# A change to a kernel

A Trainium2 kernel in raw Bass. Each change is traced through the code before it is run; then its result is given, and at the end why.

## The inputs

From the reference program:

~~~python
D_MODEL = 1024
BATCH = 1
SEQ = 512
DEPTH = 2
GRID_W = 64
CTX_LEN = 256
EPS = 1e-6
ATTN_Q_BLOCK = 128
NA_HEADS = 4
NA_HEAD_DIM = 64
NA_WIN_H = 8
NA_WIN_W = 16
NA_WIDTH = NA_HEADS * NA_HEAD_DIM
MLA_HEADS = 4
MLA_Q_RANK = 256
MLA_KV_RANK = 128
MLA_NOPE_DIM = 64
MLA_ROPE_DIM = 32
MLA_V_DIM = 64
MLA_WIDTH = MLA_HEADS * MLA_V_DIM
ROPE_THETA = 10000.0
GLA_HEADS = 4
GLA_DK = 64
GLA_DV = 128
GLA_KW = GLA_HEADS * GLA_DK
GLA_VW = GLA_HEADS * GLA_DV
GLA_GATE_RANK = 16
GLA_TAU = 16.0
GLA_CHUNK = 64
N_BRANCH = 3
N_EXPERTS = 16
EXPERT_FF = 1024
EC_CAPACITY = 2
IN_SIZES = (NA_WIDTH, NA_WIDTH, NA_WIDTH,
            MLA_Q_RANK, MLA_KV_RANK, MLA_ROPE_DIM,
            GLA_KW, GLA_KW, GLA_VW, GLA_GATE_RANK, GLA_GATE_RANK, GLA_VW,
            D_MODEL, D_MODEL, D_MODEL)
D_IN = sum(IN_SIZES)
kernel_name = 'hybrid_na_mla_gla_ec_diffusion_block'
_drawn_inputs = setup_inputs
def setup_inputs(seed: int = 0) -> dict:
    key = jax.random.key(seed)
    ks = iter(jax.random.split(key, 32))
    def nrm(shape, std):
        return jax.random.normal(next(ks), shape, jnp.float32) * std
    def gain(shape):
        return 1.0 + nrm(shape, 0.02)
    D = D_MODEL
    return {
        'x': nrm((BATCH, SEQ, D), 1.0),
        'c': nrm((BATCH, D), 1.0),
        'ctx': nrm((BATCH, CTX_LEN, D), 1.0),
        'c_ctx': nrm((D,), 1.0),
        'ada_w': nrm((DEPTH, D, 6 * D), 0.5 * D ** -0.5),
        'ada_b': nrm((DEPTH, 6 * D), 0.01),
        'norm1': gain((DEPTH, D)),
        'norm2': gain((DEPTH, D)),
        'w_in': nrm((DEPTH, D, D_IN), D ** -0.5),
        'na_rpb': nrm((DEPTH, NA_HEADS, 2 * NA_WIN_H - 1, 2 * NA_WIN_W - 1), 0.1),
        'mla_q_norm': gain((DEPTH, MLA_Q_RANK)),
        'mla_w_uq': nrm((DEPTH, MLA_Q_RANK, MLA_HEADS * (MLA_NOPE_DIM + MLA_ROPE_DIM)), MLA_Q_RANK ** -0.5),
        'mla_kv_norm': gain((DEPTH, MLA_KV_RANK)),
        'mla_w_ukv': nrm((DEPTH, MLA_KV_RANK, MLA_HEADS * (MLA_NOPE_DIM + MLA_V_DIM)), MLA_KV_RANK ** -0.5),
        'gla_w_af': nrm((DEPTH, GLA_GATE_RANK, GLA_KW), GLA_GATE_RANK ** -0.5),
        'gla_b_af': 1.0 + nrm((DEPTH, GLA_KW), 0.5),
        'gla_w_ab': nrm((DEPTH, GLA_GATE_RANK, GLA_KW), GLA_GATE_RANK ** -0.5),
        'gla_b_ab': 1.0 + nrm((DEPTH, GLA_KW), 0.5),
        'gla_o_norm': gain((DEPTH, GLA_DV)),
        'w_br_a': nrm((DEPTH, NA_WIDTH, D), NA_WIDTH ** -0.5),
        'w_br_b': nrm((DEPTH, MLA_WIDTH, D), MLA_WIDTH ** -0.5),
        'w_br_c': nrm((DEPTH, GLA_VW, D), GLA_VW ** -0.5),
        'w_out': nrm((DEPTH, D, D), D ** -0.5),
        'moe_router': nrm((DEPTH, D, N_EXPERTS), D ** -0.5),
        'moe_w_gate': nrm((DEPTH, N_EXPERTS, D, EXPERT_FF), D ** -0.5),
        'moe_w_up': nrm((DEPTH, N_EXPERTS, D, EXPERT_FF), D ** -0.5),
        'moe_w_down': nrm((DEPTH, N_EXPERTS, EXPERT_FF, D), EXPERT_FF ** -0.5),
        'final_norm': gain((D,)),
    }
def setup_inputs(seed=0):
    import zlib
    import numpy as np
    out = dict(_drawn_inputs(seed))
    spreads = {}
    factors = {'ada_b': 4.844,
     'norm1': 7.158,
     'norm2': 6.112,
     'na_rpb': 8.0,
     'mla_q_norm': 8.0,
     'mla_kv_norm': 8.0,
     'gla_o_norm': 8.0,
     'final_norm': 3.116}
    for name, (base, spread) in spreads.items():
        noise = np.random.default_rng([zlib.crc32(name.encode()), seed]).standard_normal(out[name].shape)
        drawn = base * np.exp(spread * noise) if base else spread * noise
        out[name] = __import__('jax').numpy.asarray(drawn.astype(out[name].dtype))
    for name, factor in factors.items():
        out[name] = (out[name] * factor).astype(out[name].dtype)
    return out
~~~

## The kernel

This version passes the check below. Parts that the changes do not touch are left out, as marked.

~~~python
from contextlib import ExitStack
import numpy as np
# ... lines 3 to 8 stand in the diff
P = 128
D = 1024
KD = D // P
SEQ, CTX = 512, 256
TOK = SEQ + CTX
NT = TOK // P
CT = CTX // P
# ... lines 16 to 24 left out
C = 64
NCH = TOK // C
RANK = 16
# ... lines 28 to 33 stand in the diff
O_NAQK, O_NAV, O_DQ, O_DKV = 0, 512, 768, 1024
O_GQK, O_GV, O_GA, O_OG, O_M = 1184, 1696, 2208, 2240, 2752
DMLA = QR + KVR + ROPE
K_ID, K_TRI, K_IOTA, K_WIN, K_COS, K_SIN, K_ONE = 0, 128, 384, 448, 512, 640, 768
K_ALL = 896
LAT, CX = slice(CTX, TOK), slice(0, CTX)
# ... lines 40 to 55 left out
        for half, pos in enumerate((tok // GRID_W, tok % GRID_W)):
# ... lines 57 to 63 left out
def hybrid_kernel(nc, a, out):
    ctx = ExitStack()
    with ctx:
        def sb(name, shape):
            return ctx.enter_context(nc.sbuf_tensor(name, shape, F32))
        def sem(name):
            return ctx.enter_context(nc.semaphore(name))
        def sems(name):
            return [sem(f"{name}{l}") for l in range(DEPTH)]
        KB = 256
        x_sb = sb("x_sb", [P, NT, D])
# ... lines 75 to 81 stand in the diff
        modT = sb("modT", [P, 48, 2])
        scl = sb("scl", [P, 2, KD, 2])
        router = sb("router", [P, KD, E])
        st = sb("st", [P, 64])
        stm = sb("stm", [P, 4, 8])
        mst = sb("mst", [P, 4, 12])
        top8 = sb("top8", [P, 2, 8])
        turn_s = sb("turn_s", [P, 2, NT, GE])
        hTf = hT[:, :, :].rearrange("p a b -> p (a b)")
        oTf = oT[:, :, :].rearrange("p a b -> p (a b)")
        ringf = ring[:, :, :].rearrange("p a b -> p (a b)")
        def carve(flat, kb, *dims):
            n = int(np.prod(dims))
            v = flat[:, int(kb * KB):int(kb * KB) + n]
            if len(dims) == 1:
                return v
            names = "abcd"[:len(dims)]
            return v.rearrange(f"p ({' '.join(names)}) -> p {' '.join(names)}",
                               **{c: d for c, d in zip(names, dims)})
        ar = arena[:, :]
        ident = cst[:, K_ID:K_ID + P]
# ... lines 103 to 105 left out
        ones = cst[:, K_ONE:K_ONE + P]
        xn1 = carve(ar, 0, NT, D)
        xn2 = carve(oTf, 0, NT, D)
# ... lines 109 to 141 left out
        qT, kT = carve(ar, 0, H, TOK), carve(ar, 32, H, TOK)
        mv = carve(ar, 12, NT, H, DH)
        prob = carve(ar, 78, 2, TOK)
        probT = carve(ar, 84, 2, NT, P)
        o_tok = carve(ar, 90, NT, 256)
        yT = carve(ar, 0, KD, TOK)
        w_br = carve(ar, 24, KD, D)
# ... lines 149 to 163 stand in the diff
        selT_l, selT_c = carve(ringf, 21, 2, SEQ), carve(ringf, 25, CTX)
        gate5 = carve(ringf, 26, D)
        aff = sb("aff", [P, NT, E])
        slot = sb("slot", [P, NT, E])
        fin_row = carve(ar, 0, D)
        fin = carve(ar, 4, SEQ // P, D)
        ps = [ctx.enter_context(nc.psum_tensor(f"ps{i}", [P, 512], F32)) for i in range(8)]
        rpb_scratch = [nc.dram_tensor(f"rpb_scratch{l}", [H * 15, PADW], F32, kind="Internal").ap()
# ... lines 172 to 244 left out
        m_up, m_sig, m_ok = sem("m_up"), sem("m_sig"), sem("m_ok")
        diag_ok, grow_up, grow_ok = sem("diag_ok"), sem("grow_up"), sem("grow_ok")
        y_up, y_ok = sem("y_up"), sem("y_ok")
# ... lines 248 to 259 stand in the diff
        started = sem("started")
        NJ = [sum(len(v) for v in projections(l).values()) for l in range(DEPTH)]
        NSEG = [len(segments(l)) for l in range(DEPTH)]
        NQ = [len(q_tiles(l)) for l in range(DEPTH)]
        UNITS = [H * n for n in NQ]
        NORMS = [n for l in range(DEPTH) for n in (NT, NQ[l])] + [SEQ // P]
# ... lines 266 to 272 left out
        def tile(t):
            return slice(t * P, (t + 1) * P)
# ... lines 275 to 284 left out
        def before(name, l):
            if name in ATTENTION:
                return sum(ATTENTION[name](i // 2) for i in range(l))
            return sum(COUNTS[name](i) if callable(COUNTS[name]) else COUNTS[name] for i in range(l))
        ATTENTION = {n: lambda l: UNITS[l] for n in ("s_up", "s_max", "s_exp", "p_up", "p_dve", "o_up", "o_ok")}
        ATTENTION |= {"p_act": lambda l: H * (NT - CT), "oT_up": lambda l: NQ[l], "oT_ok": lambda l: NQ[l]}
        TURNS = E // GE
        COUNTS = {
# ... lines 293 to 295 left out
            "z_up": 8, "z_act": 8, "z_dve": 8, "sp_ok": 4, "g_scan": 4, "g_exp": 8, "ke_ok": 4, "ke_up": 8, "ke_tok_ok": 8,
            "kv_up": 2 * KV_STEPS, "state_ok": 2 * KV_STEPS, "go_copied": lambda l: 2 * NQ[l],
            "mla_n": NT, "mlaT_up": lambda l: 2 * NSEG[l] + 2, "mlaT_ok": lambda l: 2 * NSEG[l] + 2,
# ... lines 299 to 306 stand in the diff
                                  "mla_root", "lg_up", "aff_exp", "aff_sh", "aff_ok", "affT_up", "top_ok", "slot_up",
                                  "slot_ok")}
        COUNTS |= {n: lambda l: UNITS[l] for n in ("a_up", "a_ok", "go_up")}
        COUNTS |= {n: lambda l: NQ[l] for n in ("go_ok", "goT_up", "goT_ok", "og_silu", "go_ms", "go_root")}
        COUNTS |= {n: lambda l: 24 * NSEG[l] for n in ("m_up", "m_sig", "m_ok")}
# ... lines 312 to 314 left out
        def _(sp):
            sp.dma_start(cst[:, :], a["constants"]).then_inc(cst_in, 16)
            sp.dma_start(x_sb[:, 0:CT, :], a["ctx"][0].rearrange("(t p) d -> p t d", p=P)).then_inc(x_in, 16)
            sp.dma_start(x_sb[:, CT:NT, :], a["x"][0].rearrange("(t p) d -> p t d", p=P)).then_inc(x_in, 16)
            def slot_read(l, i):
                kind, what = ring_loads(l)[i]
                if kind == "ada":
                    sp.wait_ge(ada_used, 12 * l + i + 1)
                elif kind == "m":
                    sp.wait_ge(m_up, before("m_up", l) + 3 * NSEG[l] * (what + 1))
# ... lines 325 to 340 stand in the diff
                    if i >= 2:
                        slot_read(l, i - 2)
                    if l and i == 0:
                        sp.wait_ge(x_ok, before("x_ok", l - 1) + moe_done(l - 1))
# ... lines 345 to 353 left out
                sp.wait_ge(y_ok, before("y_ok", l) + 2 * NQ[l])
                expert_loads(l, 0, True)
                with sp.Fori(1, TURNS) as g:
                    expert_loads(l, g, False)
            sp.wait_ge(fin_ok, SEQ // P)
            sp.dma_start(out[0].rearrange("(t p) d -> p t d", p=P), fin).then_inc(stored, 16)
# ... lines 360 to 366 stand in the diff
                rows = ((R_AB, 48, a["ada_b"][l]), (R_N1, 8, a["norm1"][l]), (R_N2, 8, a["norm2"][l]), (R_C, 8, a["c"][0]),
                        (R_CC, 8, a["c_ctx"]), (R_QN, 2, a["mla_q_norm"][l]), (R_KVN, 1, a["mla_kv_norm"][l]),
                        (R_ON, 1, a["gla_o_norm"][l]), (R_BF, 2, a["gla_b_af"][l]), (R_BB, 2, a["gla_b_ab"][l]))
                for r, n, src in rows:
                    pool.dma_start(vecs[r:r + n, :], src.rearrange("(r c) -> r c", c=P)).then_inc(vec_in, 16)
# ... lines 372 to 380 left out
                for half in range(2):
                    for h in range(H):
                        src = bass.AP(rpb_scratch[l].tensor, (h * 15 + 1 - half) * PADW, [[1, 64], [PADW, 14], [1, 64]])
                        pool.dma_start(bias_raw[64 * half:64 * half + 64, h, :, :], src).then_inc(bias_in, 16)
# ... lines 385 to 393 left out
            pool.wait_ge(x_ok, before("x_ok", DEPTH - 1) + moe_done(DEPTH - 1))
            fn = a["final_norm"]
            pool.dma_start(fin_row, bass.AP(fn.tensor, fn.offset, [[0, P], [1, D]])).then_inc(fin_in, 16)
        @block.tensor
        def _(pe):
            mm, tr = nc.tensor.matmul, nc.tensor.transpose
# ... lines 400 to 403 left out
            def project(l, name):
                w = ring_entry(l, name, WIDTH[name])
                jobs = projections(l)[name]
                for i, (c0, width, kind, where, _, _) in enumerate(jobs):
# ... lines 408 to 410 left out
                    for k in range(KD):
                        if kind == "F":
                            size = where.stop - where.start
# ... lines 414 to 474 left out
            def chunk_states(l):
                pe.wait_ge(ke_tok_ok, before("ke_tok_ok", l) + 8)
                pe.wait_ge(z_dve, before("z_dve", l) + 8)
                for i in range(KV_STEPS):
                    for d in range(2):
                        c = order(d)[i]
                        t, r = c // 2, C * (c % 2)
                        bank = ps[4 + 2 * d + i % 2]
# ... lines 483 to 589 left out
            def latent_heads(l):
# ... lines 591 to 603 left out
                def up(t):
# ... lines 605 to 629 left out
            def merge(l):
                pe.wait_ge(wbr_in, before("wbr_in", l) + 48)
                q = 0
                for j in range(KD):
                    w = ring_entry(l, "m", 3 * P, j)
                    for seg in segments(l):
                        size = seg.stop - seg.start
                        for b, kts in enumerate(((0, 1), (2, 3), (4, 5, 6, 7))):
                            if q >= 4:
                                pe.wait_ge(m_ok, before("m_ok", l) + q - 3)
# ... lines 640 to 646 left out
                pe.wait_ge(m_ok, before("m_ok", l) + q)
                for n in range(4 * NSEG[l]):
# ... lines 649 to 651 left out
                    mm(ps[n % 2][:, :], ones, diag.rearrange("p a b -> p (a b)"), start=True, stop=True).then_inc(grow_up, 1)
                pe.wait_ge(wout_in, before("wout_in", l) + 16)
                q = 0
                for t in q_tiles(l):
                    for half in range(2):
                        if q >= 4:
                            pe.wait_ge(y_ok, before("y_ok", l) + q - 3)
# ... lines 659 to 663 left out
                pe.wait_ge(y_ok, before("y_ok", l) + q)
                pe.wait_ge(grow_ok, before("grow_ok", l) + 4 * NSEG[l])
            def route(l):
# ... lines 667 to 669 left out
                last.then_inc(lg_up, 1)
                pe.wait_ge(aff_ok, before("aff_ok", l) + 1)
                for t in q_tiles(l):
                    bank, at = (ps[1], t - CT) if t >= CT else (ps[2], t)
                    last = tr(bank[0:E, tile(at)], aff[:, t, :], ident)
                last.then_inc(affT_up, 1)
                pe.wait_ge(top_ok, before("top_ok", l) + 1)
                for t in q_tiles(l):
                    last = tr(ps[3][:, t * E:(t + 1) * E], slotT[0:E, tile(t)], ident[0:E, 0:E])
# ... lines 679 to 698 stand in the diff
                        for t in range(4):
                            last = tr(ps[6 + p][:, tile(t)], selw_l[:, t, 2 * p:2 * p + 2, :].rearrange("p a b -> p (a b)"), ident)
                        last.then_inc(selT_up, 1)
                    if has_ctx:
# ... lines 703 to 742 stand in the diff
                        for half in range(2):
                            if q >= 4:
                                pe.wait_ge(x_ok, before("x_ok", l) + g * nq + (q - 3))
                            cols = slice(512 * half, 512 * half + 512)
# ... lines 747 to 751 left out
                            last.then_inc(sc_up, 1)
# ... lines 753 to 775 left out
        def _(act):
            do = nc.scalar.activation
            own = [0]
            def link(ins):
                own[0] += 1
                ins.then_inc(act_own, 1)
                act.wait_ge(act_own, own[0])
            def copies(l, name):
                for i, (_, width, kind, where, dst, scale) in enumerate(projections(l)[name]):
                    n = first_job(l, name) + i
                    if n % 2 == 0:
                        act.wait_ge(proj_up, before("proj_up", l) + n + 1)
                        m, size = (width, where.stop - where.start) if kind == "F" else (P, width)
                        do(dst, ps[n % 4][0:m, 0:size], ACT.Copy, scale=scale).then_inc(proj_act, 1)
            def squares(s, junk):
# ... lines 791 to 795 left out
                do(st[:, 16 + t0:16 + NT], st[:, 8 + t0:8 + NT], ACT.Sqrt).then_inc(nrm_root, 1)
# ... lines 797 to 802 left out
            def attention(l, i):
# ... lines 804 to 806 left out
                def exps(u):
# ... lines 808 to 813 left out
                    if t >= CT:
                        src = s_bias[:, u % 2, :] if i == 0 else ps[2 * (u % 2)][:, :]
# ... lines 816 to 830 left out
            for l in range(DEPTH):
# ... lines 832 to 891 left out
                do(mst[:, 2, :], mst[:, 1, :], ACT.Sqrt).then_inc(mla_root, 1)
                n = 0
                for f in range(3):
                    for seg in ((LAT, CX) if f == 2 else segments(l)):
                        act.wait_ge(mlaT_up, before("mlaT_up", l) + n + 1)
                        dst = dkvnT[:, seg] if f == 2 else dqnT[:, f, seg]
                        do(dst, ps[n % 4][:, 0:seg.stop - seg.start], ACT.Copy, scale=col(R_QN + f)).then_inc(mlaT_ok, 1)
                        n += 1
                q0 = q_tiles(l)[0]
                for t in range(NT):
# ... lines 902 to 910 left out
                    do(mv[:, t, :, :], kv[:, :, DH:128], ACT.Copy).then_inc(q_nope, 1)
# ... lines 912 to 917 left out
                for j in range(KD):
                    for seg in segments(l):
                        size = seg.stop - seg.start
                        for b in range(3):
                            act.wait_ge(m_up, before("m_up", l) + q + 1)
                            if q >= 2:
                                act.wait_ge(m_ok, before("m_ok", l) + q - 1)
                            do(sig[q % 2][:, 0:size], ps[2 * (q % 4)][:, 0:size], ACT.Sigmoid).then_inc(m_sig, 1)
                            q += 1
                n = 0
                for i in range(2):
                    for s in range(NSEG[l]):
                        for half in range(2):
                            act.wait_ge(grow_up, before("grow_up", l) + n + 1)
                            cols = slice(512 * half, 512 * half + 512)
                            if i == 0:
                                do(gate_row[:, s, cols], ps[n % 2][:, :], ACT.Copy).then_inc(grow_ok, 1)
                            else:
                                r = slice(0, CAPL) if s == 0 else slice(CAPL, CAPL + CAPC)
                                do(gate5[r, cols], ps[n % 2][r, :], ACT.Copy).then_inc(grow_ok, 1)
                            n += 1
                act.wait_ge(y_ok, before("y_ok", l) + 2 * NQ[l])
                squares(2 * l + 1, xn2)
                modulate(l, 1)
# ... lines 942 to 979 stand in the diff
        def _(dve):
            v = nc.vector
            own = [0]
            def link(ins):
                own[0] += 1
                ins.then_inc(dve_own, 1)
                dve.wait_ge(dve_own, own[0])
            def copies(l, name):
                for i, (_, width, kind, where, dst, scale) in enumerate(projections(l)[name]):
                    n = first_job(l, name) + i
                    if n % 2:
                        dve.wait_ge(proj_up, before("proj_up", l) + n + 1)
                        m, size = (width, where.stop - where.start) if kind == "F" else (P, width)
                        v.tensor_scalar(dst, ps[n % 4][0:m, 0:size], scale, None, ALU.mult).then_inc(proj_dve, 1)
            def root(s):
                t0 = NT - NORMS[s]
                dve.wait_ge(nrm_ss, sum(NORMS[:s + 1]))
                v.tensor_scalar(st[:, 8 + t0:8 + NT], st[:, t0:NT], 1.0 / D, EPS, ALU.mult, ALU.add).then_inc(nrm_ms, 1)
# ... lines 998 to 1000 left out
            def scaled(s, xn):
                for t in range(root(s), NT):
                    v.tensor_scalar(xn[:, t, :], x_sb[:, t, :], st[:, 24 + t:25 + t], None, ALU.mult).then_inc(xn_ok, 1)
            def modulate(l, i):
                s = 2 * l + i
                if CTX_NORMS[s]:
                    for k in range(KD):
                        dve.wait_ge(hc_up, KD * sum(CTX_NORMS[:s]) + k + 1)
                        v.tensor_scalar(hT[:, k, CX], ps[4 + k % 2][:, 0:CTX], scl[:, i, k, 1:2], modT[:, 24 * i + k, 1:2],
                                        ALU.mult, ALU.add).then_inc(h_ctx, 1)
# ... lines 1011 to 1065 left out
            for l in range(DEPTH):
# ... lines 1067 to 1158 left out
                v.tensor_scalar(mst[:, 1, 6:12], mst[:, 0, 6:12], 1.0 / QR, EPS, ALU.mult, ALU.add).then_inc(mla_ms, 1)
# ... lines 1160 to 1197 left out
                for j in range(KD):
                    for seg in segments(l):
                        size = seg.stop - seg.start
                        for b in range(3):
                            dve.wait_ge(m_sig, before("m_sig", l) + q + 1)
                            br = ps[2 * (q % 4) + 1][:, 0:size]
# ... lines 1204 to 1211 stand in the diff
                dve.wait_ge(m_ok, before("m_ok", l) + q)
                n = 0
                for i in range(2):
                    for s in range(NSEG[l]):
                        for half in range(2):
# ... lines 1217 to 1219 left out
                            v.tensor_tensor(diag, ident.unsqueeze(1).to_broadcast([P, 4, P]),
                                            modT[:, m0:m0 + 4, s:s + 1].to_broadcast([P, 4, P]), ALU.mult).then_inc(diag_ok, 1)
# ... lines 1222 to 1224 left out
                for t in q_tiles(l):
                    for half in range(2):
                        cols = slice(512 * half, 512 * half + 512)
# ... lines 1228 to 1235 stand in the diff
                modulate(l, 1)
                dve.wait_ge(lg_up, before("lg_up", l) + 1)
                nt = NT - q0
                lg = ps[0][:, q0 * E:NT * E].rearrange("p (t e) -> p t e", e=E)
                link(v.tensor_reduce(st[:, 48 + q0:48 + NT], lg, AX_X, ALU.max))
                v.tensor_tensor(aff[:, q0:NT, :], lg, st[:, 48 + q0:48 + NT].unsqueeze(2).to_broadcast([P, nt, E]), ALU.subtract
# ... lines 1242 to 1245 left out
                v.tensor_tensor(aff[:, q0:NT, :], aff[:, q0:NT, :], st[:, 56 + q0:56 + NT].unsqueeze(2).to_broadcast([P, nt, E]),
                                ALU.mult).then_inc(aff_ok, 1)
# ... lines 1248 to 1256 left out
                cols = slice(q0 * P, TOK)
                link(v.tensor_scalar(chosen[0:E, cols], work[0:E, cols], 0.0, None, ALU.is_lt))
                for seg in segs:
                    last = v.tensor_tensor_scan(slotT[0:E, seg], ones[0:E, 0:1].to_broadcast([E, seg.stop - seg.start]),
                                                chosen[0:E, seg], 0.0, ALU.mult, ALU.add)
                link(last)
                link(v.tensor_tensor(slotT[0:E, cols], slotT[0:E, cols], chosen[0:E, cols], ALU.mult))
                v.tensor_scalar(slotT[0:E, cols], slotT[0:E, cols], 1.0, None, ALU.subtract).then_inc(top_ok, 1)
                dve.wait_ge(slot_up, before("slot_up", l) + 1)
# ... lines 1266 to 1274 stand in the diff
                    for t in range(q0, NT):
                        dst, i, cap = (sel_l, t - CT, CAPL) if t >= CT else (sel_c, t, CAPC)
                        last = v.tensor_tensor(dst[:, i, :, :], iota[:, 0:cap].unsqueeze(1).to_broadcast([P, GE, cap]),
                                               turn_s[:, 0, t, :].unsqueeze(2).to_broadcast([P, GE, cap]), ALU.is_equal)
                    last.then_inc(turn_own, 1)
                    dve.wait_ge(turn_own, before("turn_own", l) + g * 3 + 3)
                    for t in range(q0, NT):
                        src, dst, i, cap = (sel_l, selw_l, t - CT, CAPL) if t >= CT else (sel_c, selw_c, t, CAPC)
# ... lines 1283 to 1322 stand in the diff
                            cols = slice(512 * half, 512 * half + 512)
                            dve.wait_ge(sc_up, before("sc_up", l) + g * nq + (q + 1))
                            v.tensor_tensor(x_sb[:, t, cols], x_sb[:, t, cols], ps[q % 4][:, :], ALU.add).then_inc(x_ok, 1)
# ... lines 1326 to 1346 left out
~~~

## The check

Each version is built for the chip and then run in the instruction-level simulator with its race detector on. The run must end, and the outputs must be finite and agree with the reference within bounds. A version can fail by a data race, a semaphore race, a deadlock, NaN or inf, wrong values, a read of memory that it has not written, or a refusal by the build. The simulator fills memory that was never written with NaN and refuses most reads of bytes that still belong to an earlier tile.

## Change 1, to the kernel above

~~~diff
--- before.py
+++ after.py
@@ -3,6 +3,7 @@
 import concourse.bass as bass
 from concourse import mybir
 F32 = mybir.dt.float32
+F32R = mybir.dt.float32r
 ALU = mybir.AluOpType
 ACT = mybir.ActivationFunctionType
 AX_X = mybir.AxisListType.X
@@ -28,6 +29,23 @@
 E = 16
 CAPL, CAPC = 2 * SEQ // E, 2 * CTX // E
 GE = 4
+ROWS = CAPL + CAPC
+GRAIN = 4
+SLOTS = 3
+def turn_loads():
+    gate_up = [[(j, m, half, part) for half in range(2) for m in ("gate", "up") for part in range(2)] for j in range(GE)]
+    down = [[(j, "down", half, part) for half in range(2) for part in range(2)] for j in range(GE)]
+    out = list(gate_up[0])
+    for j in range(GE):
+        out += (gate_up[j + 1] if j + 1 < GE else []) + down[j]
+    return out
+LOADS = turn_loads()
+PER_TURN = len(LOADS)
+def used(j, matrix, half):
+    return SLOTS + LOADS.index((j, matrix, half, 1)) + 1
+def turned_after(i):
+    j, rest = LOADS[i][0], LOADS[i][1:]
+    return j - 1 if j and rest == ("gate", 0, 0) else j if j == GE - 1 and rest == ("up", 1, 1) else None
 NEG = -1.0e30
 WIN = 31
 PADW = 2 * GRID_W - 1
@@ -75,7 +93,14 @@
         hT = sb("hT", [P, KD, TOK])
         oT = sb("oT", [P, KD, TOK])
         ring = sb("ring", [P, 2, 16 * KB])
-        arena = sb("arena", [P, 96 * KB])
+        with nc.sbuf_tensor("arena", [P, 96 * KB], F32) as arena:
+            pass
+        def sbr(name, shape):
+            return ctx.enter_context(nc.sbuf_tensor(name, shape, F32R))
+        w_hi, w_lo = sbr("w_hi", [P, SLOTS, GRAIN, 512]), sbr("w_lo", [P, SLOTS, GRAIN, 512])
+        xg_hi, xg_lo = sbr("xg_hi", [P, KD, GE, ROWS]), sbr("xg_lo", [P, KD, GE, ROWS])
+        hidT_hi, hidT_lo = sbr("hidT_hi", [P, KD, ROWS]), sbr("hidT_lo", [P, KD, ROWS])
+        rest = sb("rest", [P, 18 * KB])
         cst = sb("cst", [P, K_ALL])
         vT = sb("vT", [P, R_ALL])
         silc = sb("silc", [P, 2, KD])
@@ -149,15 +174,14 @@
         w_out = carve(ar, 56, KD, D)
         gate_row = carve(ar, 88, 2, D)
         sig = [carve(ringf, 12, SEQ), carve(ringf, 14, SEQ)]
-        part = carve(ringf, 30, SEQ)
+        branch = carve(ringf, 30, SEQ)
         diag = carve(ringf, 30, 4, P)
-        ex = [carve(ar, 16 * i, KD, 512) for i in range(6)]
+        w_in_slot = [carve(ar, 78, GRAIN, 512), carve(ar, 86, GRAIN, 512), carve(hTf, 16, GRAIN, 512)]
         affT, work = carve(hTf, 0, TOK), carve(hTf, 3, TOK)
         chosen, slotT = carve(hTf, 6, TOK), carve(hTf, 9, TOK)
-        xg = carve(hTf, 0, KD, GE, CAPL + CAPC)
-        ye_l, ye_c = carve(hTf, 12, 2, D), carve(hTf, 20, D)
+        ye_l, ye_c = carve(hTf, 0, 2, D), carve(hTf, 8, D)
+        xg_sum = carve(hTf, 12, 2, GE * ROWS)
         hid = carve(ringf, 0, D)
-        hidT = carve(ringf, 4, KD, CAPL + CAPC)
         g_act = carve(ringf, 7, 2, 512)
         sel_l, selw_l = carve(ringf, 11, 4, GE, CAPL), carve(ringf, 15, 4, GE, CAPL)
         sel_c, selw_c = carve(ringf, 19, CT, GE, CAPC), carve(ringf, 20, CT, GE, CAPC)
@@ -248,12 +272,14 @@
         lg_up, aff_exp, aff_sh, aff_ok, affT_up, top_ok, slot_up, slot_ok = (
             sem("lg_up"), sem("aff_exp"), sem("aff_sh"), sem("aff_ok"), sem("affT_up"), sem("top_ok"),
             sem("slot_up"), sem("slot_ok"))
-        ex_in = [sem(f"ex_in{i}") for i in range(6)]
+        ex_in = [sem(f"ex_in{i}") for i in range(SLOTS)]
+        w_hi_ok, w_lo_ok, w_used = sem("w_hi_ok"), sem("w_lo_ok"), sem("w_used")
         sel_ok, selT_up, selT_ok = sem("sel_ok"), sem("selT_up"), sem("selT_ok")
-        xg_up, xg_act, xg_dve = sem("xg_up"), sem("xg_act"), sem("xg_dve")
-        gu_up, gu_silu, hid_ok = sem("gu_up"), sem("gu_silu"), sem("hid_ok")
+        xg_up, xg_sum_ok, xg_hi_ok, xg_lo_ok = sem("xg_up"), sem("xg_sum_ok"), sem("xg_hi_ok"), sem("xg_lo_ok")
+        xg_zero = sem("xg_zero")
+        gu_silu, hid_ok = sem("gu_silu"), sem("hid_ok")
         hidT_up, hidT_act, hidT_dve = sem("hidT_up"), sem("hidT_act"), sem("hidT_dve")
-        ye_up, ye_ok, sc_up, x_ok = sem("ye_up"), sem("ye_ok"), sem("sc_up"), sem("x_ok")
+        ye_ok, sc_up, x_ok = sem("ye_ok"), sem("sc_up"), sem("x_ok")
         fin_in, fin_ok, stored = sem("fin_in"), sem("fin_ok"), sem("stored")
         dve_own, act_own = sem("dve_own"), sem("act_own")
         turn_own = sem("turn_own")
@@ -299,8 +325,9 @@
             "qk_up": NT, "q_nope": NT, "qk_tok": NT, "qkT_up": NT, "qkT_act": lambda l: NQ[l], "qkT_dve": NT,
             "y_up": lambda l: 2 * NQ[l], "y_ok": lambda l: 2 * NQ[l],
             "sel_ok": TURNS, "selT_up": lambda l: TURNS * (1 + NSEG[l]), "selT_ok": lambda l: TURNS * (1 + NSEG[l]),
-            "xg_up": 8 * TURNS, "xg_act": 4 * TURNS, "xg_dve": 4 * TURNS, "gu_up": 4 * E, "gu_silu": 2 * E, "hid_ok": 2 * E,
-            "hidT_up": 2 * E, "hidT_act": E, "hidT_dve": E, "ye_up": 2 * E, "ye_ok": 2 * E, "turn_own": 3 * TURNS,
+            "xg_up": KD * TURNS, "xg_sum_ok": KD * TURNS, "xg_hi_ok": KD * TURNS, "xg_lo_ok": KD * TURNS,
+            "w_hi_ok": PER_TURN * TURNS, "w_lo_ok": PER_TURN * TURNS, "w_used": PER_TURN * TURNS,
+            "gu_silu": 2 * E, "hid_ok": 2 * E, "hidT_up": 2 * E, "hidT_act": 2 * E, "hidT_dve": 2 * E, "ye_ok": 2 * E, "turn_own": 3 * TURNS,
             "sc_up": lambda l: 2 * TURNS * NQ[l], "x_ok": lambda l: 2 * TURNS * NQ[l],
         }
         COUNTS |= {n: 1 for n in ("rpb_padded", "vecs_up", "vecs_ok", "silu_ok", "mod_ok", "mla_ss", "mla_ms",
@@ -325,16 +352,13 @@
                 else:
                     sp.wait_ge(proj_up, before("proj_up", l) + last_job(l, kind))
             def expert_loads(l, g, first):
-                for j in range(GE):
-                    for i, (name, half) in enumerate((("moe_w_gate", 0), ("moe_w_up", 0), ("moe_w_gate", 1),
-                                                      ("moe_w_up", 1), ("moe_w_down", 0), ("moe_w_down", 1))):
-                        if not first or j:
-                            if i < 4:
-                                sp.wait_ge(gu_up, g * (4 * GE) + (before("gu_up", l) + 4 * (j - 1) + i + 1))
-                            else:
-                                sp.wait_ge(ye_up, g * (2 * GE) + (before("ye_up", l) + 2 * (j - 1) + i - 3))
-                        src = a[name][l, bass.ds(g * GE + j, 1), :, 512 * half:512 * half + 512]
-                        sp.dma_start(ex[i], src.rearrange("e (k p) n -> p (e k) n", p=P)).then_inc(ex_in[i], 16)
+                for i, (j, matrix, half, part) in enumerate(LOADS):
+                    if not first or i >= SLOTS:
+                        sp.wait_ge(w_lo_ok, before("w_lo_ok", l) + g * PER_TURN + (i - SLOTS + 1))
+                    elif i == 2:
+                        sp.wait_ge(lg_up, l + 1)
+                    src = a["moe_w_" + matrix][l, bass.ds(g * GE + j, 1), part * 512:part * 512 + 512, 512 * half:512 * half + 512]
+                    sp.dma_start(w_in_slot[i % SLOTS], src.rearrange("e (k p) n -> p (e k) n", p=P)).then_inc(ex_in[i % SLOTS], 16)
             for l in range(DEPTH):
                 for i, (kind, what) in enumerate(ring_loads(l)):
                     n = l * RL + i
@@ -360,7 +384,8 @@
             sp.wait_ge(stored, 16)
         @block.gpsimd
         def _(pool):
-            nc.gpsimd.memset(mst[:, :, :], 1.0).then_inc(started, 1)
+            nc.gpsimd.memset(mst[:, 0:2, :], 1.0).then_inc(w_used, SLOTS)
+            nc.gpsimd.memset(mst[:, 2:4, :], 1.0).then_inc(started, 1)
             for l in range(DEPTH):
                 if l:
                     pool.wait_ge(x_ok, before("x_ok", l - 1) + moe_done(l - 1))
@@ -679,20 +704,36 @@
                 last.then_inc(slot_up, 1)
             def experts(l):
                 has_ctx = NSEG[l] - 1
-                rows = CAPL + CAPC * has_ctx
                 ns = 2 + has_ctx
                 nq = 2 * NQ[l]
-                with pe.Fori(0, E // GE) as g:
+                def product(g, i, bank, x_hi, x_lo, k0, part):
+                    pe.wait_ge(w_lo_ok, before("w_lo_ok", l) + g * PER_TURN + (i + 1))
+                    for k in range(GRAIN):
+                        for n, (x, w) in enumerate(((x_hi, w_hi), (x_lo, w_hi), (x_hi, w_lo))):
+                            last = mm(bank[0:ROWS, :], x(k0 + k), w[:, i % SLOTS, k, :], start=part == 0 and k == 0 and n == 0,
+                                      stop=part == 1 and k == GRAIN - 1 and n == 2)
+                    last.then_inc(w_used, 1)
+                def hidden_turned(g, j):
+                    pe.wait_ge(hid_ok, before("hid_ok", l) + g * 8 + (2 * j + 2))
+                    if j:
+                        pe.wait_ge(hidT_dve, before("hidT_dve", l) + g * 8 + 2 * j)
+                    for b in range(2):
+                        for k in range(4):
+                            last = tr(ps[4 + b][:, k * ROWS:(k + 1) * ROWS], hid[0:ROWS, tile(4 * b + k)], ident[0:ROWS, 0:ROWS])
+                        last.then_inc(hidT_up, 1)
+                if not has_ctx:
+                    pe.wait_ge(xg_zero, 2)
+                with pe.Fori(0, TURNS) as g:
                     pe.wait_ge(sel_ok, before("sel_ok", l) + g + 1)
                     for dt in range(KD):
                         if dt >= 2:
-                            pe.wait_ge((xg_act, xg_dve)[dt % 2], before("xg_act", l) + g * 4 + ((dt - 2) // 2 + 1))
+                            pe.wait_ge(xg_sum_ok, before("xg_sum_ok", l) + g * KD + (dt - 1))
                         bank = ps[4 + dt % 2]
                         for t in range(4):
                             last = mm(bank[:, 0:GE * CAPL], xn2[:, CT + t, tile(dt)], sel_l[:, t, :, :].rearrange("p a b -> p (a b)"),
                                       start=t == 0, stop=t == 3)
                         for t in range(CT * has_ctx):
-                            last = mm(bank[:, GE * CAPL:GE * (CAPL + CAPC)], xn2[:, t, tile(dt)],
+                            last = mm(bank[:, GE * CAPL:GE * ROWS], xn2[:, t, tile(dt)],
                                       sel_c[:, t, :, :].rearrange("p a b -> p (a b)"), start=t == 0, stop=t == CT - 1)
                         last.then_inc(xg_up, 1)
                     for p in range(2):
@@ -703,40 +744,22 @@
                         for t in range(CT):
                             last = tr(ps[0][:, tile(t)], selw_c[:, t, :, :].rearrange("p a b -> p (a b)"), ident)
                         last.then_inc(selT_up, 1)
-                    pe.wait_ge(xg_act, before("xg_act", l) + g * 4 + 4)
-                    pe.wait_ge(xg_dve, before("xg_dve", l) + g * 4 + 4)
+                    pe.wait_ge(xg_lo_ok, before("xg_lo_ok", l) + g * KD + KD)
                     pe.wait_ge(selT_ok, before("selT_ok", l) + g * ns + ns)
-                    def gate_up(j):
-                        for half in range(2):
-                            if j:
+                    for i, (j, matrix, half, part) in enumerate(LOADS):
+                        if matrix != "down":
+                            if j and matrix == "gate" and part == 0:
                                 pe.wait_ge(hid_ok, before("hid_ok", l) + g * 8 + (2 * (j - 1) + half + 1))
-                            for which in range(2):
-                                i = 2 * half + which
-                                pe.wait_ge(ex_in[i], g * (16 * GE) + 16 * (l * E + j + 1))
-                                for k in range(KD):
-                                    last = mm(ps[i][0:rows, :], xg[:, k, j, 0:rows], ex[i][:, k, :], start=k == 0, stop=k == KD - 1)
-                                last.then_inc(gu_up, 1)
-                    gate_up(0)
-                    for j in range(GE):
-                        if j + 1 < GE:
-                            gate_up(j + 1)
-                        pe.wait_ge(hid_ok, before("hid_ok", l) + g * 8 + (2 * j + 2))
-                        pe.nop(nofuse=True)
-                        for part_i in range(2):
-                            for k in range(4):
-                                last = tr(ps[4 + part_i][:, k * rows:(k + 1) * rows], hid[0:rows, tile(4 * part_i + k)],
-                                          ident[0:rows, 0:rows])
-                            last.then_inc(hidT_up, 1)
-                        pe.wait_ge(hidT_act, before("hidT_act", l) + g * 4 + (j + 1))
-                        pe.wait_ge(hidT_dve, before("hidT_dve", l) + g * 4 + (j + 1))
-                        for half in range(2):
-                            if j:
-                                pe.wait_ge(ye_ok, before("ye_ok", l) + g * 8 + (2 * (j - 1) + half + 1))
-                            pe.wait_ge(ex_in[4 + half], g * (16 * GE) + 16 * (l * E + j + 1))
-                            for k in range(KD):
-                                last = mm(ps[6 + half][0:rows, :], hidT[:, k, 0:rows], ex[4 + half][:, k, :],
-                                          start=k == 0, stop=k == KD - 1)
-                            last.then_inc(ye_up, 1)
+                            product(g, i, ps[2 * half + (matrix == "up")], lambda k: xg_hi[:, k, j, :], lambda k: xg_lo[:, k, j, :],
+                                    GRAIN * part, part)
+                            if turned_after(i) is not None:
+                                hidden_turned(g, turned_after(i))
+                            continue
+                        if half == 0 and part == 0:
+                            pe.wait_ge(hidT_dve, before("hidT_dve", l) + g * 8 + (2 * j + 2))
+                        if j and part == 0:
+                            pe.wait_ge(ye_ok, before("ye_ok", l) + g * 8 + (2 * (j - 1) + half + 1))
+                        product(g, i, ps[6 + half], lambda k: hidT_hi[:, k, :], lambda k: hidT_lo[:, k, :], GRAIN * part, part)
                     pe.wait_ge(ye_ok, before("ye_ok", l) + g * 8 + 8)
                     q = 0
                     for t in q_tiles(l):
@@ -942,38 +965,56 @@
                 act.wait_ge(aff_sh, before("aff_sh", l) + 1)
                 do(aff[:, q0:NT, :], aff[:, q0:NT, :], ACT.Exp).then_inc(aff_exp, 1)
                 has_ctx = NSEG[l] - 1
-                rows = CAPL + CAPC * has_ctx
                 ns = 2 + has_ctx
-                with act.Fori(0, E // GE) as g:
-                    for dt in range(0, KD, 2):
+                with act.Fori(0, TURNS) as g:
+                    def high(i):
+                        act.wait_ge(ex_in[i % SLOTS], 16 * TURNS * PER_TURN // SLOTS * l + g * (16 * PER_TURN // SLOTS)
+                                    + 16 * (i // SLOTS + 1))
+                        act.wait_ge(w_used, before("w_used", l) + g * PER_TURN + (i + 1))
+                        do(w_hi[:, i % SLOTS, :, :], w_in_slot[i % SLOTS], ACT.Copy).then_inc(w_hi_ok, 1)
+                    def silu(j, half):
+                        act.wait_ge(w_used, before("w_used", l) + g * PER_TURN + used(j, "gate", half))
+                        if j:
+                            act.wait_ge(hid_ok, before("hid_ok", l) + g * 8 + (2 * (j - 1) + half + 1))
+                        do(g_act[0:ROWS, half, :], ps[2 * half][0:ROWS, :], ACT.Silu).then_inc(gu_silu, 1)
+                    def hidden_high(j):
+                        if j:
+                            act.wait_ge(w_used, before("w_used", l) + g * PER_TURN + used(j - 1, "down", 1))
+                        for b in range(2):
+                            act.wait_ge(hidT_up, before("hidT_up", l) + g * 8 + (2 * j + b + 1))
+                            do(hidT_hi[:, 4 * b:4 * b + 4, :], ps[4 + b][:, 0:4 * ROWS].rearrange("p (a b) -> p a b", a=4), ACT.Copy
+                               ).then_inc(hidT_act, 1)
+                    for i in range(SLOTS):
+                        high(i)
+                    for dt in range(KD):
                         act.wait_ge(xg_up, before("xg_up", l) + g * KD + (dt + 1))
+                        if dt >= 2:
+                            act.wait_ge(xg_lo_ok, before("xg_lo_ok", l) + g * KD + (dt - 1))
                         for s in range(1 + has_ctx):
-                            c = slice(0, CAPL) if s == 0 else slice(CAPL, rows)
-                            b = slice(GE * c.start, GE * c.stop)
-                            last = do(xg[:, dt, :, c], ps[4][:, b].rearrange("p (a b) -> p a b", a=GE), ACT.Identity,
+                            c, n = ((0, CAPL), (CAPL, CAPC))[s]
+                            last = do(xg_sum[:, dt % 2, GE * c:GE * (c + n)], ps[4 + dt % 2][:, GE * c:GE * (c + n)], ACT.Identity,
                                       scale=scl[:, 1, dt, s:s + 1], bias=modT[:, 24 + dt, s:s + 1])
-                        last.then_inc(xg_act, 1)
+                        last.then_inc(xg_sum_ok, 1)
+                        act.wait_ge(xg_sum_ok, before("xg_sum_ok", l) + g * KD + (dt + 1))
+                        for s in range(1 + has_ctx):
+                            c, n = ((0, CAPL), (CAPL, CAPC))[s]
+                            last = do(xg_hi[:, dt, :, c:c + n], xg_sum[:, dt % 2, GE * c:GE * (c + n)].rearrange("p (a b) -> p a b", a=GE),
+                                      ACT.Copy)
+                        last.then_inc(xg_hi_ok, 1)
                     for p in range(2):
                         act.wait_ge(selT_up, before("selT_up", l) + g * ns + (p + 1))
                         do(selT_l[:, p, :], ps[6 + p][:, :], ACT.Copy).then_inc(selT_ok, 1)
                     if has_ctx:
                         act.wait_ge(selT_up, before("selT_up", l) + g * ns + 3)
                         do(selT_c, ps[0][:, 0:CTX], ACT.Copy).then_inc(selT_ok, 1)
-                    def silu(j):
-                        for half in range(2):
-                            act.wait_ge(gu_up, before("gu_up", l) + g * 16 + (4 * j + 2 * half + 1))
-                            if j:
-                                act.wait_ge(hid_ok, before("hid_ok", l) + g * 8 + (2 * (j - 1) + half + 1))
-                            do(g_act[0:rows, half, :], ps[2 * half][0:rows, :], ACT.Silu).then_inc(gu_silu, 1)
-                    silu(0)
-                    for j in range(GE):
-                        if j + 1 < GE:
-                            silu(j + 1)
-                        act.wait_ge(hidT_up, before("hidT_up", l) + g * 8 + (2 * j + 1))
-                        if j:
-                            act.wait_ge(ye_up, before("ye_up", l) + g * 8 + 2 * j)
-                        do(hidT[:, 0:4, 0:rows], ps[4][:, 0:4 * rows].rearrange("p (a b) -> p a b", a=4), ACT.Copy
-                           ).then_inc(hidT_act, 1)
+                    for i in range(SLOTS, PER_TURN + SLOTS):
+                        j, matrix, half, part = LOADS[i - SLOTS]
+                        if part == 1 and matrix == "gate":
+                            silu(j, half)
+                        if i < PER_TURN:
+                            high(i)
+                        if turned_after(i - SLOTS) is not None:
+                            hidden_high(turned_after(i - SLOTS))
             act.wait_ge(x_ok, before("x_ok", DEPTH - 1) + moe_done(DEPTH - 1))
             squares(2 * DEPTH, fin)
         @block.vector
@@ -1204,8 +1245,8 @@
                             if b == 0:
                                 v.tensor_tensor(yT[:, j, seg], sig[q % 2][:, 0:size], br, ALU.mult).then_inc(m_ok, 1)
                             else:
-                                link(v.tensor_tensor(part[:, 0:size], sig[q % 2][:, 0:size], br, ALU.mult))
-                                v.tensor_tensor(yT[:, j, seg], yT[:, j, seg], part[:, 0:size], ALU.add).then_inc(m_ok, 1)
+                                link(v.tensor_tensor(branch[:, 0:size], sig[q % 2][:, 0:size], br, ALU.mult))
+                                v.tensor_tensor(yT[:, j, seg], yT[:, j, seg], branch[:, 0:size], ALU.add).then_inc(m_ok, 1)
                                 if b == 1:
                                     dve.wait_ge(m_ok, before("m_ok", l) + q + 1)
                             q += 1
@@ -1228,8 +1269,8 @@
                         dve.wait_ge(y_up, before("y_up", l) + q + 1)
                         if q:
                             dve.wait_ge(y_ok, before("y_ok", l) + q)
-                        link(v.tensor_tensor(part, ps[2 + q % 4][:, :], gate_row[:, 0 if t >= CT else 1, cols], ALU.mult))
-                        v.tensor_tensor(x_sb[:, t, cols], x_sb[:, t, cols], part, ALU.add).then_inc(y_ok, 1)
+                        link(v.tensor_tensor(branch, ps[2 + q % 4][:, :], gate_row[:, 0 if t >= CT else 1, cols], ALU.mult))
+                        v.tensor_tensor(x_sb[:, t, cols], x_sb[:, t, cols], branch, ALU.add).then_inc(y_ok, 1)
                         q += 1
                 dve.wait_ge(y_ok, before("y_ok", l) + q)
                 scaled(2 * l + 1, xn2)
@@ -1266,9 +1307,40 @@
                 v.tensor_copy(slot[:, q0:NT, :], ps[3][:, q0 * E:NT * E].rearrange("p (t e) -> p t e", e=E)).then_inc(slot_ok, 1)
                 dve.wait_ge(slot_ok, before("slot_ok", l) + 1)
                 has_ctx = NSEG[l] - 1
-                rows = CAPL + CAPC * has_ctx
                 nq = 2 * NQ[l]
-                with dve.Fori(0, E // GE) as g:
+                if not has_ctx:
+                    for buf in (xg_hi, xg_lo):
+                        v.tensor_scalar(buf[:, :, :, CAPL:ROWS].rearrange("p a b c -> p (a b) c"),
+                                        ones[:, 0:CAPC].unsqueeze(1).to_broadcast([P, KD * GE, CAPC]), 0.0, None, ALU.mult
+                                        ).then_inc(xg_zero, 1)
+                with dve.Fori(0, TURNS) as g:
+                    def low(i):
+                        dve.wait_ge(w_hi_ok, before("w_hi_ok", l) + g * PER_TURN + (i + 1))
+                        dve.wait_ge(w_used, before("w_used", l) + g * PER_TURN + (i + 1))
+                        v.tensor_tensor(w_lo[:, i % SLOTS, :, :], w_in_slot[i % SLOTS], w_hi[:, i % SLOTS, :, :].bitcast(F32),
+                                        ALU.subtract).then_inc(w_lo_ok, 1)
+                    def hidden(j, half):
+                        dve.wait_ge(w_used, before("w_used", l) + g * PER_TURN + used(j, "up", half))
+                        dve.wait_ge(gu_silu, before("gu_silu", l) + g * 8 + (2 * j + half + 1))
+                        if j:
+                            dve.wait_ge(hidT_up, before("hidT_up", l) + g * 8 + 2 * j)
+                        v.tensor_tensor(hid[0:ROWS, 512 * half:512 * half + 512], g_act[0:ROWS, half, :],
+                                        ps[2 * half + 1][0:ROWS, :], ALU.mult).then_inc(hid_ok, 1)
+                    def hidden_low(j):
+                        if j:
+                            dve.wait_ge(w_used, before("w_used", l) + g * PER_TURN + used(j - 1, "down", 1))
+                        for b in range(2):
+                            dve.wait_ge(hidT_act, before("hidT_act", l) + g * 8 + (2 * j + b + 1))
+                            v.tensor_tensor(hidT_lo[:, 4 * b:4 * b + 4, :], ps[4 + b][:, 0:4 * ROWS].rearrange("p (a b) -> p a b", a=4),
+                                            hidT_hi[:, 4 * b:4 * b + 4, :].bitcast(F32), ALU.subtract).then_inc(hidT_dve, 1)
+                    def results(j, half):
+                        cols = slice(512 * half, 512 * half + 512)
+                        dve.wait_ge(w_used, before("w_used", l) + g * PER_TURN + used(j, "down", half))
+                        r = 64 * (j % 2)
+                        last = v.tensor_tensor(ye_l[r:r + 64, j // 2, cols], ps[6 + half][0:64, :], gate5[0:64, cols], ALU.mult)
+                        if has_ctx:
+                            last = v.tensor_tensor(ye_c[32 * j:32 * j + 32, cols], ps[6 + half][64:96, :], gate5[64:96, cols], ALU.mult)
+                        last.then_inc(ye_ok, 1)
                     v.tensor_copy(turn_s[:, 0, q0:NT, :], slot[:, q0:NT, bass.ds(g * GE, GE)]).then_inc(turn_own, 1)
                     v.tensor_copy(turn_s[:, 1, q0:NT, :], aff[:, q0:NT, bass.ds(g * GE, GE)]).then_inc(turn_own, 1)
                     dve.wait_ge(turn_own, before("turn_own", l) + g * 3 + 2)
@@ -1283,40 +1355,26 @@
                         last = v.tensor_tensor(dst[:, i, :, :], src[:, i, :, :],
                                                turn_s[:, 1, t, :].unsqueeze(2).to_broadcast([P, GE, cap]), ALU.mult)
                     last.then_inc(sel_ok, 1)
-                    for dt in range(1, KD, 2):
-                        dve.wait_ge(xg_up, before("xg_up", l) + g * KD + (dt + 1))
+                    for i in range(SLOTS):
+                        low(i)
+                    for dt in range(KD):
+                        dve.wait_ge(xg_hi_ok, before("xg_hi_ok", l) + g * KD + (dt + 1))
                         for s in range(1 + has_ctx):
-                            c = slice(0, CAPL) if s == 0 else slice(CAPL, rows)
-                            b = slice(GE * c.start, GE * c.stop)
-                            last = v.tensor_scalar(xg[:, dt, :, c], ps[5][:, b].rearrange("p (a b) -> p a b", a=GE),
-                                                   scl[:, 1, dt, s:s + 1], modT[:, 24 + dt, s:s + 1], ALU.mult, ALU.add)
-                        last.then_inc(xg_dve, 1)
-                    def hidden(j):
-                        for half in range(2):
-                            dve.wait_ge(gu_up, before("gu_up", l) + g * 16 + (4 * j + 2 * half + 2))
-                            dve.wait_ge(gu_silu, before("gu_silu", l) + g * 8 + (2 * j + half + 1))
-                            if j:
-                                dve.wait_ge(hidT_up, before("hidT_up", l) + g * 8 + 2 * j)
-                            v.tensor_tensor(hid[0:rows, 512 * half:512 * half + 512], g_act[0:rows, half, :],
-                                            ps[2 * half + 1][0:rows, :], ALU.mult).then_inc(hid_ok, 1)
-                    hidden(0)
-                    for j in range(GE):
-                        dve.wait_ge(hidT_up, before("hidT_up", l) + g * 8 + (2 * j + 2))
-                        if j:
-                            dve.wait_ge(ye_up, before("ye_up", l) + g * 8 + 2 * j)
-                        v.tensor_copy(hidT[:, 4:8, 0:rows], ps[5][:, 0:4 * rows].rearrange("p (a b) -> p a b", a=4)
-                                      ).then_inc(hidT_dve, 1)
-                        if j + 1 < GE:
-                            hidden(j + 1)
-                        for half in range(2):
-                            cols = slice(512 * half, 512 * half + 512)
-                            dve.wait_ge(ye_up, before("ye_up", l) + g * 8 + (2 * j + half + 1))
-                            r = 64 * (j % 2)
-                            last = v.tensor_tensor(ye_l[r:r + 64, j // 2, cols], ps[6 + half][0:64, :], gate5[0:64, cols], ALU.mult)
-                            if has_ctx:
-                                last = v.tensor_tensor(ye_c[32 * j:32 * j + 32, cols], ps[6 + half][64:96, :], gate5[64:96, cols],
-                                                       ALU.mult)
-                            last.then_inc(ye_ok, 1)
+                            c, n = ((0, CAPL), (CAPL, CAPC))[s]
+                            last = v.tensor_tensor(xg_lo[:, dt, :, c:c + n],
+                                                   xg_sum[:, dt % 2, GE * c:GE * (c + n)].rearrange("p (a b) -> p a b", a=GE),
+                                                   xg_hi[:, dt, :, c:c + n].bitcast(F32), ALU.subtract)
+                        last.then_inc(xg_lo_ok, 1)
+                    for i in range(SLOTS, PER_TURN + SLOTS):
+                        j, matrix, half, part = LOADS[i - SLOTS]
+                        if part == 1 and matrix == "up":
+                            hidden(j, half)
+                        if part == 1 and matrix == "down":
+                            results(j, half)
+                        if i < PER_TURN:
+                            low(i)
+                        if turned_after(i - SLOTS) is not None:
+                            hidden_low(turned_after(i - SLOTS))
                     q = 0
                     for t in q_tiles(l):
                         for half in range(2):
~~~

### Trace

1. The hunks in order.
 - Header: F32R is added, with ROWS = 96, GRAIN = 4, SLOTS = 3, LOADS, PER_TURN, `used` and `turned_after`.
 - Memory: the arena's 96 KiB is opened and closed; w_hi/w_lo, xg_hi/xg_lo, hidT_hi/hidT_lo and `rest` follow.
 - Views: `part` becomes `branch`; w_in_slot lies in ar 78, ar 86 and hTf 16; ye_l/ye_c move to hTf 0/8; xg_sum is hTf 12.
 - Semaphores: ex_in shrinks to three; w_hi_ok, w_lo_ok, w_used, xg_sum_ok, xg_hi_ok, xg_lo_ok and xg_zero come in; gu_up, ye_up, xg_act and xg_dve go.
 - COUNTS follow these names.
 - SP: expert_loads moves 48 slabs a turn.
 - Pool: the mst memset is split, and one half raises w_used by 3.
 - PE: `product` and `hidden_turned` on banks 0-3, 6/7 and 4/5.
 - ACT: high, silu, hidden_high, xg_sum and xg_hi.
 - DVE: branch, zeroing, low, hidden, hidden_low, results and xg_lo.

2. Space. w_hi and w_lo take 3*4*512*4 = 24,576 bytes each. xg_hi and xg_lo take 8*4*96*4 = 12,288 each. hidT_hi and hidT_lo take 8*96*4 = 3,072 each. `rest` is 18,432. The sum is 49,152 + 24,576 + 6,144 + 18,432 = 98,304 bytes, exactly the arena's 96 KiB. `rest` spans KiB 78 to 96, which is where w_in_slot 0 and 1 lie (78-86, 86-94). If the allocator gives the freed range back in order, growth is nil.

3. Do the early loads overwrite live data? Slot 1 at 86-94 covers part of gate_row (88-96), and w_hi covers yT (0-24). SP waits `y_ok ... 2 * NQ[l]` before expert_loads, and high(0) follows a load, so the readers of yT and gate_row are done. Slot 2 at hTf 16-24 lies in hT, read by the router; `elif i == 2: sp.wait_ge(lg_up, l + 1)` closes it. xg_sum (hTf 12-15) is beyond slotT (9-12) and is written after xg_up, which follows the router on PE.

4. The order of LOADS. `out = list(gate_up[0])`, then for each j gate_up[j+1] plus down[j]. gate_up has 8 entries, down 4:
 - gate_up 0: 0-7; gate_up 1: 8-15; down 0: 16-19.
 - gate_up 2: 20-27; down 1: 28-31.
 - gate_up 3: 32-39; down 2: 40-43; down 3: 44-47.
 PER_TURN = 48, a multiple of 3, so slots line up between turns. `turned_after` gives 0 at 8, 1 at 20, 2 at 32 and, by its last arm, 3 at 39.

5. w_used baseline. The memset's `.then_inc(w_used, SLOTS)` gives 3; each product adds 1. high(i) waits base + i + 1, that is 3 + products >= i + 1, hence product i-3 is done: the last user of that slot. Can pool and PE increments meet a wait in either order? Product 0 needs w_lo_ok 1, which needs high(0), which needs w_used >= 1, which only the pool supplies. So the two are ordered. The Trainium skill says compute semaphores go up by 1; it does not say that 3 is refused.

6. First trips. ACT runs high(0..2), the xg work, then i = 3 upward. At i = 4, LOADS[1] = gate half 0 part 1: silu(0,0) waits 3+1+1 = 5, two products. These need only highs 0 and 1, issued. DVE at i = 6 runs hidden(0,0), waiting used = 7, products 0-3; low(3) was issued at i = 3. PE after product 8 runs hidden_turned(0), waiting hid_ok 2; hidden(0,1) comes at DVE i = 10, with lows up to 9 issued. It needs product 7. No cycle. ACT at i = 11 runs hidden_high(0), waiting hidT_up 1 and 2, which PE gives after product 8. Good.

7. Middle trips. At i = 23 (LOADS[20]), ACT has issued high(23) and calls hidden_high(1), which waits `used(0, "down", 1)` = 3 + 19 + 1 = 23: products 0-19. All their highs are issued, as are the lows on DVE by the same order. At i = 35, hidden_high(2) waits 3 + 31 + 1 = 35, products 0-31, with highs through 35 issued. Both pass.

8. Does the last trip hold as well, since its turning point is the special arm? turned_after(39) = 3, so the call is at i = 42. ACT executes `if i < PER_TURN: high(i)` with i = 42, then hidden_high(3). That begins `act.wait_ge(w_used, before("w_used", l) + g * PER_TURN + used(j - 1, "down", 1))`, with used(2, "down", 1) = 3 + 43 + 1 = 47. For l = 0, g = 0 the wait is w_used >= 47, so 44 products, 0 through 43.

9. Can product 43 run? PE's `pe.wait_ge(w_lo_ok, ... + (i + 1))` asks for 44, which low(43) gives. low(43) waits `w_hi_ok ... (i + 1)` = 44, which only high(43) gives. high(43) is at ACT i = 43, the iteration after hidden_high(3). ACT sits in the wait at i = 42 and does not reach it. With highs 0-42 issued, products 0-42 at most complete, and w_used stops at 3 + 43 = 46, one short of 47.

10. Could another increment make up the one? w_used is raised only by the pool's memset (3, once) and by `last.then_inc(w_used, 1)` in product. DVE does not help: at i = 42 it issues low(42) then hidden_low(3), which waits the same 47, so low(43) stands behind it too. PE reaches 40-42: hidden_turned(3) waits hid_ok 8 (hidden(3,1) is at i = 42, before low(42), needing product 39) and hidT_dve 6, given by hidden_low(2). Then PE stops at product 43. SP's next loads wait on w_lo_ok. The cycle ACT, PE, DVE is closed, in the first turn of layer 0, on every schedule.

11. Faults before that point? Banks 4/5: hidden_turned(j) waits hidT_dve 2*j, so the prior readers are done. DVE reads bank 4 after hidT_act while ACT goes to bank 5, different banks. xg_sum's two buffers are held by xg_lo_ok dt-1. g_act and banks 0-3 are held by hid_ok. results reads banks 6/7, held by ye_ok. The zeroed columns of xg matter only when has_ctx is 0, and xg_zero 2 covers them. New float32r operands are SBUF matmul inputs written by ACT and DVE; the Trainium skill states no rule that refuses them. No earlier failure appears.

12. Weighing. The certain fault is the wait for 47 at ACT i = 42, reachable only by product 43, whose high cast stands behind the wait. Only a build refusal or a fault met earlier in the run could precede it, and nothing printed points to one. Forecast: the first turn hangs.

Verdict before the run: it deadlocks (chance of passing: 3 in 100).

### Result

The version deadlocked.

~~~text
DeadlockException: Deadlock detected!
simulate(): machine quiescent with 29 timeline(s) still parked — deadlock:
  core 0 I-12392: parked on SemWait { wait: SyncWait { sync_type: semaphore, id: 194, ant_name: Some("w_used"), wait_mode: sem_ge_reg, wait_value: None, wait_reg: Some("DVE_tmp_12389") }, receive_overhead_ns: 11 }
  core 0 I-215: parked on SemWait { wait: SyncWait { sync_type: semaphore, id: 193, ant_name: Some("w_lo_ok"), wait_mode: sem_ge_imm, wait_value: Some(44), wait_reg: None }, receive_overhead_ns: 0 }
  core 0 I-4923: parked on SemWait { wait: SyncWait { sync_type: semaphore, id: 193, ant_name: Some("w_lo_ok"), wait_mode: sem_ge_reg, wait_value: None, wait_reg: Some("PE_tmp_4920") }, receive_overhead_ns: 29 }
  core 0 I-9465: parked on SemWait { wait: SyncWait { sync_type: semaphore, id: 194, ant_name: Some("w_used"), wait_mode: sem_ge_reg, wait_value: None, wait_reg: Some("Activation_tmp_9462") }, receive_overhead_ns: 4 }
  core 0 I-975: 
~~~

## Trying a fix

Steps 8 to 10 found this: the w_used waits of I-9465 and I-12392 are hidden_high(3) and hidden_low(3); the w_lo_ok waits, 44 in I-215, need low(43). The message is cut at I-975. Both calls must follow slab 43; PE needs no change.

~~~diff
--- before.py
+++ after.py
@@ -1014,6 +1014,6 @@
                         if i < PER_TURN:
                             high(i)
-                        if turned_after(i - SLOTS) is not None:
-                            hidden_high(turned_after(i - SLOTS))
+                        if turned_after(i - SLOTS - 1) is not None:
+                            hidden_high(turned_after(i - SLOTS - 1))
             act.wait_ge(x_ok, before("x_ok", DEPTH - 1) + moe_done(DEPTH - 1))
             squares(2 * DEPTH, fin)
@@ -1374,6 +1374,6 @@
                         if i < PER_TURN:
                             low(i)
-                        if turned_after(i - SLOTS) is not None:
-                            hidden_low(turned_after(i - SLOTS))
+                        if turned_after(i - SLOTS - 1) is not None:
+                            hidden_low(turned_after(i - SLOTS - 1))
                     q = 0
                     for t in q_tiles(l):
~~~

The calls move to i = 12, 24, 36 and 43. At 43 both halves of slab 43 are issued, so product 43 can raise w_used to 47. Products 16, 28, 40 and 44 still get their hidden halves before high(47) waits for product 44. At i = 3 the index is -1, whose entry gives None. What stays open is a later fault that the hang hid: a race, layer 1's zeroed columns, or the float32r values. Chance of passing: 77 in 100.

The patched version passed the check.

The run confirms that the hang is gone and that no race, wrong value or refusal lay behind it in the simulator; the patched version was not run on a chip. The patch cures the cycle. For the first three experts too, the hidden casts now stand behind one more slab cast. Delaying only the last expert's two calls would do as well by the code. The two hunks were not tested apart.

## Why change 1 failed

The deciding rule is in the code: each stream runs in order, so a wait whose count needs an item that stands later in the same stream cannot end. The Trainium skill on debugging hangs lists unsatisfiable waits as a cause, so a chip would hang too. Before the change the down products read their weights straight from the DMA loads, so no slab cast in the ACT and DVE streams could stand behind the wait.

The trace in hindsight. The forecast of the trace was right, and steps 8 to 10 decided it; they hold. Step 2 made its result depend on the allocator returning the freed range in order, and step 11 left the float32r operands to the build. The build accepted the sizes and the operands, and the pass of the patched version shows no harmful overlap; the addresses themselves are not printed. The increment of 3 left open in step 5 was accepted as well. The hang came in the first turn of layer 0. Which layer runs without context is set by `segments`, which is among the lines left out; the patched version ran both layers and passed, which agrees with what step 11 says of those columns.

To carry over. When a change puts producers and later consumers into one software-pipelined instruction stream, check at every trip, special and last ones included, that each wait needs, directly or through other streams, only items whose producers on that same stream are already issued. Count the awaited item against the loop index.
